# A change to a kernel

A Trainium2 kernel in raw Bass. Each change is traced through the code before it is run; then its result is given, and at the end why.

## The inputs

From the reference program:

~~~python
D_MODEL = 1024
BATCH = 1
SEQ = 512
DEPTH = 1
CHUNK = 64
EPS = 1e-6
GMLP_BLOCK = 128
GMLP_GROUPS = 4
GMLP_GROUP_DIM = 128
GMLP_WIDTH = GMLP_GROUPS * GMLP_GROUP_DIM
HG_HEADS = 8
HG_DK = 128
HG_DV = D_MODEL // HG_HEADS
HG_WIDTH = HG_HEADS * HG_DK
HG_VWIDTH = HG_HEADS * HG_DV
N_BRANCH = 2
D_FF = 4 * D_MODEL
IN_SPLITS = (GMLP_WIDTH, GMLP_WIDTH, HG_WIDTH, HG_WIDTH, HG_VWIDTH, HG_VWIDTH, D_MODEL, D_MODEL)
IN_COLS = sum(IN_SPLITS)
DEPTH_2 = 2
N_A = DEPTH_2 // 2
N_B = DEPTH_2 - N_A
N_HEADS = 16
HEAD_DIM = D_MODEL // N_HEADS
CONV_W = 3
D_FF_2 = 2816
Q_BLOCK = 128
_drawn_inputs = setup_inputs
def setup_inputs(seed=0):
    out = dict(first_inputs(seed))
    for name, value in second_inputs(seed + 1).items():
        if name != "x":
            out[name + "_2"] = value
    return out
def setup_inputs(seed=0):
    import zlib
    import numpy as np
    out = dict(_drawn_inputs(seed))
    spreads = {}
    factors = {'gmlp_ln_g': 3.265,
     'gmlp_ln_b': 8.0,
     'gmlp_bs': 2.757,
     'hg_norm_g': 2.942,
     'attn_norm_2': 3.383,
     'ffn_norm_2': 5.384,
     'kv_norm_2': 28.985,
     'k_norm_2': 31.997,
     'q_norm_2': 27.439}
    for name, (base, spread) in spreads.items():
        noise = np.random.default_rng([zlib.crc32(name.encode()), seed]).standard_normal(out[name].shape)
        drawn = base * np.exp(spread * noise) if base else spread * noise
        out[name] = __import__('jax').numpy.asarray(drawn.astype(out[name].dtype))
    for name, factor in factors.items():
        out[name] = (out[name] * factor).astype(out[name].dtype)
    return out
~~~

## The kernel

This version passes the check below. Parts that the changes do not touch are left out, as marked.

~~~python
from contextlib import ExitStack, contextmanager
import numpy as np
import concourse.bass as bass
from concourse import mybir
P = 128
SEQ = 512
D = 1024
DT = D // P
GROUPS = 4
HEADS_H = 8
D_FF1 = 4 * D
FF1_CHUNKS = D_FF1 // D
D_FF2 = 2816
FF2_TILES = D_FF2 // P
FF2_CHUNKS = (8, 8, 6)
HEADS_A = 16
HEAD_DIM = 64
EPS = 1e-6
BLK = SEQ // P
HALVES = (64, 32, 16, 8, 4, 2, 1)
LEVELS = len(HALVES)
NEG = -1e30
EXP_AND_LOG = 6
# ... lines 24 to 32 stand in the diff
        ORDER += [("heads", 4 * _h + i) for i in range(4)]
    ORDER += FILL.get(_h, [])
for _name, _n in [("upa", 8), ("upb", 8), ("out1", 8), ("ff1", 64), ("conv_b", 8), ("conv_ch", 16), ("out2", 8),
                  ("ffn_0", 68), ("k", 8), ("v", 8), ("f", 1), ("qg", 16), ("out3", 8), ("ffn_1", 68)]:
    ORDER += [(_name, i) for i in range(_n)]
AT = {key: i for i, key in enumerate(ORDER)}
START = {name: i for (name, n), i in AT.items() if n == 0}
N_PANELS = len(ORDER)
LEVEL_GROUPS = ((0, 1), (2, 3), (4, 5), (6,))
GROUPS_L = len(LEVEL_GROUPS)
CONST_COLS, PARAM_COLS = {}, {}
_at = 0
for _name, _n in [("ident", P), ("ones", P), ("halves", P), ("minus", P), ("neg", P), ("reset", SEQ),
                  ("levels", LEVELS * P // 2), ("onehot", HEADS_A), ("eps", 1)]:
    CONST_COLS[_name] = (_at, _n)
    _at += _n
N_CONST = _at
_at = 0
for _name, _n in [("norm_mix", DT), ("norm_ffn", DT), ("final_norm", DT), ("attn_0", DT), ("attn_1", DT),
                  ("ffn_0", DT), ("ffn_1", DT), ("kv", DT), ("hg_norm", 1), ("k_norm", 1), ("q_norm", 1),
                  ("b_f", 1), ("a_conv", 3 * DT), ("conv_0", 3 * FF2_TILES), ("conv_1", 3 * FF2_TILES)]:
    PARAM_COLS[_name] = (_at, _n)
    _at += _n
N_PARAM = _at
R_MIX, R_HEAD, R_FFN, R_FINAL, R_ATTN0, R_FFN0, R_ATTN1, R_K, R_Q, R_FFN1 = 0, 1, 9, 10, 11, 12, 13, 14, 22, 30
S_MIX, S_FFN, S_FFN0, S_ATTN1, S_FFN1 = range(5)
X_MIX, X_FFN, X_ATTN0, X_FFN0, X_KV, X_Q, X_FFN1 = range(7)
HID_HEADS, HID_MIX, HID_FF1, HID_CONV, HID_FFN0, HID_ATTN, HID_FFN1 = 0, 8, 16, 48, 56, 78, 86
# ... lines 61 to 69 left out
def build(nc, xT, panels, const, param, rows, ws, outT):
    F, R, BF = mybir.dt.float32, mybir.dt.float32r, mybir.dt.bfloat16
# ... lines 72 to 74 left out
    with ctx:
# ... lines 76 to 83 left out
        x_hi = sb("x_hi", [P, DT, SEQ], R)
        x_lo = sb("x_lo", [P, DT, SEQ], R)
        hid_hi = sb("hid_hi", [P, DT, SEQ], R)
        hid_lo = sb("hid_lo", [P, DT, SEQ], R)
        gm_hi = sb("gm_hi", [P, GROUPS, SEQ], R)
        gm_lo = sb("gm_lo", [P, GROUPS, SEQ], R)
# ... lines 90 to 95 left out
        arena = sb("arena", [P, ARENA])
        def c(name):
            a, n = CONST_COLS[name]
            return consts[:, a:a + n]
        def gain(name, i=0):
            a, _ = PARAM_COLS[name]
            return params[:, a + i:a + i + 1]
        used = [0]
        def take(*shape):
            n = int(np.prod(shape))
            a = used[0]
            used[0] += n
            assert used[0] <= ARENA, used[0]
            v = arena[:, a:a + n]
            if len(shape) == 2:
                v = v.rearrange("p (a n) -> p a n", a=shape[0])
            return v
        squares = take(2, SEQ)
        sum_sq = take(SEQ)
        o_sq, o_inv, o_tmp = squares[:, 0, :], squares[:, 1, :], sum_sq
        common = used[0]
        y = take(DT, SEQ)
        after_y = used[0]
        zu, zv, gb = x[:, 0:GROUPS, :], x[:, GROUPS:DT, :], x
        rows_sb, ws_sb, vn = y[:, 0:3, :], y[:, 3, :].rearrange("p (a n) -> p a n", a=GROUPS), y[:, 4:8, :]
        ln_stats, ln_mv = take(BLK, 6), take(BLK, 2)
        ln_root, ln_inv = take(BLK), take(BLK)
        after_ln = used[0]
        used[0] = after_ln
        qk = take(2 + LEVELS, SEQ)
        first_sq = qk[:, 0:DT, :]
        z, za, g, cum = take(SEQ), take(SEQ), take(SEQ), take(SEQ)
        q, k, vT, silu_o = take(SEQ), take(SEQ), take(SEQ), take(SEQ)
        z_o = take(SEQ)
        v_nat, k_nat, scores = take(BLK, P), take(BLK - 1, P), take(BLK, P)
        state = k_nat
        chunk_decay = take(BLK)
        used[0] = after_y
        gy = take(2, SEQ)
        used[0] = after_y
        relu = take(2, SEQ)
        relu_sq = take(2, SEQ)
        used[0] = common
        conv_b = take(DT, SEQ)
        padded = take(2, SEQ + 2)
        conv_c, conv_t, conv_u, conv_o = take(2, SEQ), take(2, SEQ), take(2, SEQ), take(2, SEQ)
        assert used[0] <= ARENA - 2 * SEQ
        used[0] = ARENA - 2 * SEQ
        inv_final, sum_sq_2 = take(SEQ), take(SEQ)
        used[0] = common
        k_all, v_all = take(DT, SEQ), take(DT, SEQ)
        attn_common = used[0]
        k_raw, v_raw, k_sq = take(2, SEQ), take(2, SEQ), take(2, SEQ)
        k_inv = take(SEQ)
        used[0] = attn_common
        OFF_P = [0, 128, 384, 768]
        OFF_T = [0, 512, 896, 1152]
        prob, prob_t = take(1280), take(1280)
        gate, gate_l = take(2, SEQ), take(SEQ)
        q_raw, q_n, q_sq = take(SEQ), take(SEQ), take(SEQ)
        q_inv = q_sq
        key_bias, o_all = take(SEQ), take(SEQ)
        log_c, log_pick = squares[:, 0, :], squares[:, 1, :]
        logit, logit_a = prob[:, 0:SEQ], prob[:, SEQ:2 * SEQ]
        row_max, row_neg, row_sum, row_inv = take(BLK), take(BLK), take(BLK), take(BLK)
# ... lines 161 to 164 left out
        evicted = sem("evicted")
# ... lines 166 to 180 left out
        f_log, f_k, k_done, q_log, q_arg, q_sig, q_done, o_log, o_arg, o_sig, o_gate = (sem(n) for n in (
            "f_log", "f_k", "k_done", "q_log", "q_arg", "q_sig", "q_done", "o_log", "o_arg", "o_sig", "o_gate"))
# ... lines 183 to 187 left out
        spans_done, decays_done, keys_decayed, queries_decayed = (sem(n) for n in (
            "spans_done", "decays_done", "keys_decayed", "queries_decayed"))
        o_made, o_squared, y_b, cum_done = sem("o_made"), sem("o_squared"), sem("y_b"), sem("cum_done")
# ... lines 191 to 233 left out
        def _(pool):
# ... lines 235 to 242 left out
            def decay_keys(h, tiles):
                for n in tiles:
                    if n == 0:
                        pool.wait_ge(k_done, h + 1)
                        nc.gpsimd.tensor_tensor(qk[:, 0, :], qk[:, 0, :], k[:, :], ALU.mult).then_inc(keys_decayed, 1)
                        continue
                    half = HALVES[n - 1]
                    lv = qk[:, 1 + n, :].rearrange("p (b s h) -> p b s h", s=2, h=half)[:, :, 0, :]
                    kv = k[:, :].rearrange("p (b s h) -> p b s h", s=2, h=half)[:, :, 0, :]
                    nc.gpsimd.tensor_tensor(lv, lv, kv, ALU.mult).then_inc(keys_decayed, 1)
            for p in range(S["heads"] + FEED):
                low(p)
            for h in range(HEADS_H):
# ... lines 256 to 258 left out
                pool.wait_ge(decays_done, h * 4 + 1)
                decay_keys(h, [0])
                low(p + 4)
                pool.wait_ge(decays_done, h * 4 + 2)
                decay_keys(h, [1, 2, 3, 4])
                low(p + 5)
                pool.wait_ge(decays_done, h * 4 + 3)
                decay_keys(h, [5, 6, 7])
                for e in range(len(FILL.get(h, []))):
                    low(p + 6 + e)
            for p in range(AT["gb", 4] + FEED, N_PANELS):
                low(p)
        @block.scalar
        def _(act):
            steps = Steps(act, act_steps)
            def high(p):
                if p >= N_PANELS:
                    return
                act.wait_ge(w_in[p % RING], 16 * (p // RING + 1))
                if p >= RING:
                    act.wait_ge(made, p - RING + 1)
                nc.scalar.copy(w_hi[:, p % RING, :], w_raw[:, p % RING, :]).then_inc(w_high, 1)
# ... lines 281 to 293 left out
            def log_sigmoid_part(dst, src, done):
                steps.done(nc.scalar.activation(dst, src, ACT.Abs))
                steps.wait()
                steps.done(nc.scalar.activation(dst, dst, ACT.Exp, scale=-1.0))
                steps.wait()
                nc.scalar.activation(dst, dst, ACT.Ln, bias=1.0).then_inc(done, 1)
# ... lines 300 to 303 left out
            def split_x(m, name):
                split(x_hi[:, m, :], x[:, m, :], gain(name, m)).then_inc(x_high, 1)
            act.wait_ge(param_in, 16)
            for m in range(DT):
                act.wait_ge(x_in[m], 16)
                split_x(m, "norm_mix")
                if m == 0 or m == 6:
                    high(m // 6)
# ... lines 312 to 314 left out
            for m in range(8):
                high(m + 2)
# ... lines 317 to 326 left out
            def split_gmlp():
                for gr in range(GROUPS):
                    act.wait_ge(y_a, gr + 1)
                    split(gm_hi[:, gr, :], zu[:, gr, :]).then_inc(gm_high, 1)
            def head(h, a):
                p = AT["heads", 4 * h] if h is not None else AT["gb", 4]
                high(p + 2)
                if h is not None:
                    act.wait_ge(evicted, p + 1)
                    log_sigmoid_part(za[:, :], z[:, :], f_log)
# ... lines 337 to 346 left out
                        act.wait_ge(diag_made, a + 1)
                        act.wait_ge(keys_decayed, a * (LEVELS + 1) + (LEVELS + 1))
                    nc.scalar.activation(k[:, :], za[:, :], ACT.Exp).then_inc(k_done, 1)
                if a is not None:
                    act.wait_ge(o_arg, a + 1)
                    nc.scalar.activation(z_o[:, :], z_o[:, :], ACT.Exp).then_inc(o_sig, 1)
                high(p + 3)
                if h is not None:
                    act.wait_ge(evicted, p + 2)
                    act.wait_ge(k_done, h + 1)
                    log_sigmoid_part(za[:, :], z[:, :], q_log)
                high(p + 4)
                if h is not None:
                    act.wait_ge(q_arg, h + 1)
                    nc.scalar.activation(za[:, :], za[:, :], ACT.Exp).then_inc(q_sig, 1)
                    act.wait_ge(spans_done, h * 3 + 1)
                    nc.scalar.activation(qk[:, 0, :], qk[:, 0, :], ACT.Exp).then_inc(decays_done, 1)
                if h == 1:
                    split_gmlp()
                high(p + 5)
                if h is not None:
                    act.wait_ge(spans_done, h * 3 + 2)
                    nc.scalar.activation(qk[:, 2:6, :], qk[:, 2:6, :], ACT.Exp).then_inc(decays_done, 1)
                if a is not None:
                    act.wait_ge(o_made, a + 1)
                    nc.scalar.activation(o_sq[:, :], ps[:, 7, :], ACT.Square).then_inc(o_squared, 1)
                if h is not None:
                    act.wait_ge(spans_done, h * 3 + 3)
                    nc.scalar.activation(qk[:, 6:, :], qk[:, 6:, :], ACT.Exp).then_inc(decays_done, 1)
                    nc.scalar.activation(qk[:, 1, :], cum[:, :], ACT.Exp)
                    nc.scalar.activation(chunk_decay[:, :], cum[:, P - 1:SEQ:P], ACT.Exp).then_inc(decays_done, 1)
                if a is not None:
                    root(R_HEAD + a, ps[:, 2, :], 1.0 / P, o_inv[:, :])
                if h is not None:
                    for e in range(len(FILL.get(h, []))):
                        high(p + 6 + e)
                if a is not None:
                    act.wait_ge(y_b, a + 1)
                    split(hid_hi[:, a, :], o_tmp[:, :]).then_inc(hid_high, 1)
                if h is not None:
                    act.wait_ge(evicted, p + 4)
                    log_sigmoid_part(z_o[:, :], silu_o[:, :], o_log)
            load_exp_and_log()
            for h in range(HEADS_H):
                head(h, h - 1 if h > 0 else None)
            head(None, HEADS_H - 1)
            for m in range(DT):
                act.wait_ge(evicted, AT["ga", m] + 1)
                nc.scalar.activation(y[:, m, :], y[:, m, :], ACT.Sigmoid).then_inc(gate_a, 1)
                high(S["upa"] + m + 2)
            for m in range(DT):
                act.wait_ge(evicted, AT["gb", m] + 1)
                nc.scalar.activation(gb[:, m, :], gb[:, m, :], ACT.Sigmoid).then_inc(gate_b, 1)
                high(S["upb"] + m + 2)
            for m in range(DT):
                act.wait_ge(y_mixed, m + 1)
                act.wait_ge(made, S["out1"])
                split(hid_hi[:, m, :], y[:, m, :]).then_inc(hid_high, 1)
            def residual(p0, s, name):
                for m in range(DT):
                    high(p0 + m + FEED)
                    act.wait_ge(evicted, p0 + m + 1)
                    square_x(s, m)
                    if name:
                        split_x(m, name)
            residual(S["out1"], S_FFN, "norm_ffn")
            def ff1_up(ch):
                p0 = S["ff1"] + 16 * ch
                for m in range(DT):
                    high(p0 + m + FEED)
                    if ch == 0 and m == 0:
                        stream_root(R_FFN)
                    act.wait_ge(hid_raw, 8 * ch + (m + 1))
                    split(hid_hi[:, m, :], relu_sq[:, m % 2, :]).then_inc(hid_high, 1)
            for ch in range(FF1_CHUNKS):
                ff1_up(ch)
                if ch < FF1_CHUNKS - 1:
                    for m in range(DT):
                        high(S["ff1"] + 16 * ch + 8 + m + FEED)
            for m in range(DT):
                p = S["ff1"] + 16 * FF1_CHUNKS - 8 + m
                high(p + FEED)
# ... lines 429 to 438 left out
            for m in range(DT):
                high(S["conv_b"] + m + FEED)
# ... lines 441 to 445 left out
            for m in range(DT):
                p = S["conv_ch"] + 2 * m
                high(p + FEED)
                high(p + FEED + 1)
# ... lines 450 to 452 left out
            def ffn(l):
# ... lines 454 to 456 left out
                for n, size in enumerate(FF2_CHUNKS):
                    for m in range(size):
                        p = p0 + 2 * m
                        high(p + FEED)
# ... lines 461 to 465 left out
                        high(p + FEED + 1)
# ... lines 467 to 472 left out
                    else:
                        for m in range(DT):
                            high(p0 + m + FEED)
# ... lines 476 to 481 left out
            for m in range(DT):
                high(S["k"] + m + FEED)
# ... lines 484 to 489 left out
            for m in range(DT):
                high(S["v"] + m + FEED)
# ... lines 492 to 495 left out
            high(S["f"] + FEED)
# ... lines 497 to 519 left out
            def pair(m, a):
                p = S["qg"] + 2 * m if m is not None else None
                if m is not None:
                    high(p + FEED)
# ... lines 524 to 531 left out
                if m is not None:
                    high(p + FEED + 1)
                if a is not None:
                    softmax(2 * a + 1)
                if m is not None:
                    root(R_Q + m, ps[:, 7, :], 1.0 / HEAD_DIM, q_inv[:, :])
                    act.wait_ge(evicted, p + 2)
                    log_sigmoid_part(gate_l[:, :], gate[:, m % 2, :], gate_log)
# ... lines 540 to 550 left out
            high(S["out3"] + FEED)
            pair(None, DT - 1)
            for m in range(DT):
                if m > 0:
                    high(S["out3"] + m + FEED)
# ... lines 556 to 560 left out
        def _(dve):
# ... lines 562 to 570 left out
            def scale_out(dst, p):
                wait_made(p)
                return v.tensor_tensor(dst, bank(p), inv_rms[:, :], ALU.mult)
# ... lines 574 to 589 left out
            def low_x(n, m, name):
                dve.wait_ge(x_high, 8 * n + m + 1)
                v.scalar_tensor_tensor(x_lo[:, m, :], x[:, m, :], gain(name, m), x_hi[:, m, :].bitcast(F),
                                       ALU.mult, ALU.subtract).then_inc(x_low, 1)
# ... lines 594 to 618 left out
            for m in range(8):
                scale_out(zu[:, m, :] if m < 4 else zv[:, m - 4, :], m).then_inc(evicted, 1)
            lng, lnb, bs = rows_sb[:, 0, :], rows_sb[:, 1, :], rows_sb[:, 2, :]
            def layer_norm(b):
                link(v.tensor_scalar(vn[:, b, :], ps[:, 2 + b, :], ln_mv[:, b, 0:1], ln_inv[:, b:b + 1],
                                     ALU.subtract, ALU.mult))
                link(v.tensor_tensor(vn[:, b, :], vn[:, b, :], lng, ALU.mult))
# ... lines 626 to 635 left out
            def gmlp_out(gr):
                dve.wait_ge(mixed, gr + 1)
                bias = bs[:, gr * P:(gr + 1) * P].unsqueeze(1).broadcast_to([P, BLK, P])
                v.tensor_tensor(zv[:, gr, :].rearrange("p (b n) -> p b n", b=BLK),
                                ps[:, 2 + gr, :].rearrange("p (b n) -> p b n", b=BLK),
                                bias, ALU.add).then_inc(mixed_read, 1)
                dve.wait_ge(mixed_read, gr + 1)
                v.tensor_tensor(zu[:, gr, :], zu[:, gr, :], zv[:, gr, :], ALU.mult).then_inc(y_a, 1)
            def low_gmlp(gr):
                dve.wait_ge(gm_high, gr + 1)
                v.tensor_tensor(gm_lo[:, gr, :], zu[:, gr, :], gm_hi[:, gr, :].bitcast(F),
                                ALU.subtract).then_inc(gm_low, 1)
            def take_levels(gr, a):
                if gr == 0 and a > 0:
                    dve.wait_ge(o_made, a)
                dve.wait_ge(level_made, a * GROUPS_L + (gr + 1))
                lv = c("levels").bitcast(mybir.dt.int32)
                for at, n in enumerate(LEVEL_GROUPS[gr]):
                    half = HALVES[n]
                    got = ps[:, 4 + gr % 2, at * 2 * P:(at + 1) * 2 * P]
# ... lines 656 to 664 left out
                if gr == 1:
# ... lines 666 to 671 left out
            def states(a):
                dve.wait_ge(kv_made, a + 1)
                link(v.tensor_copy(state[:, 0, :], ps[:, 3, 0:P]))
                for n in range(1, BLK - 1):
                    ins = v.scalar_tensor_tensor(state[:, n, :], state[:, n - 1, :], chunk_decay[:, n:n + 1],
                                                 ps[:, 3, n * P:(n + 1) * P], ALU.mult, ALU.add)
# ... lines 678 to 680 left out
            def span(n):
                if n == 0:
                    last = cum[:, P - 1:SEQ:P].unsqueeze(2).broadcast_to([P, BLK, P])
                    return v.tensor_tensor(qk[:, 0, :].rearrange("p (b n) -> p b n", b=BLK), last,
                                           cum[:, :].rearrange("p (b n) -> p b n", b=BLK), ALU.subtract)
                half = HALVES[n - 1]
                lv = qk[:, 1 + n, :].rearrange("p (b s h) -> p b s h", s=2, h=half)
                cu = cum[:, :].rearrange("p (b s h) -> p b s h", s=2, h=half)
                mid = cu[:, :, 0, half - 1:half].broadcast_to([P, SEQ // (2 * half), half])
                v.tensor_tensor(lv[:, :, 0, :], mid, cu[:, :, 0, :], ALU.subtract)
                return v.tensor_tensor(lv[:, :, 1, :], cu[:, :, 1, :], mid, ALU.subtract)
            def decay_queries(tiles):
                for n in tiles:
                    half = HALVES[n - 1]
                    lv = qk[:, 1 + n, :].rearrange("p (b s h) -> p b s h", s=2, h=half)[:, :, 1, :]
                    qv = q[:, :].rearrange("p (b s h) -> p b s h", s=2, h=half)[:, :, 1, :]
                    v.tensor_tensor(lv, lv, qv, ALU.mult).then_inc(queries_decayed, 1)
            def fill_out(p):
                name, m = ORDER[p]
                scale_out(y[:, m, :] if name == "ga" else gb[:, m, :], p).then_inc(evicted, 1)
            def head(h, a):
                p = AT["heads", 4 * h] if h is not None else AT["gb", 4]
                if h is not None:
                    if a is not None:
                        dve.wait_ge(q_done, h)
                    scale_out(z[:, :], p).then_inc(evicted, 1)
                    if h == 0:
                        gmlp_stats()
                    if a is not None:
                        take_levels(0, a)
                        dve.wait_ge(cum_done, h)
                    dve.wait_ge(f_log, h + 1)
                    link(v.scalar_tensor_tensor(g[:, :], z[:, :], 0.0, za[:, :], ALU.min, ALU.subtract))
                    v.tensor_tensor(za[:, :], g[:, :], z[:, :], ALU.subtract).then_inc(f_k, 1)
                else:
                    fill_out(p)
                    take_levels(0, a)
                if a is not None:
                    dve.wait_ge(o_log, a + 1)
                    v.scalar_tensor_tensor(z_o[:, :], silu_o[:, :], 0.0, z_o[:, :], ALU.min,
                                           ALU.subtract).then_inc(o_arg, 1)
                if h is not None:
                    v.tensor_tensor_scan(cum[:, :], c("reset"), g[:, :], 0.0, ALU.mult, ALU.add).then_inc(cum_done, 1)
                if h == 0:
                    gmlp_norm()
                if a is not None:
                    take_levels(1, a)
                    dve.wait_ge(o_sig, a + 1)
                    v.tensor_tensor(silu_o[:, :], silu_o[:, :], z_o[:, :], ALU.mult).then_inc(o_gate, 1)
                if h is not None:
                    dve.wait_ge(k_done, h + 1)
                    scale_out(z[:, :], p + 1).then_inc(evicted, 1)
                else:
                    fill_out(p + 1)
                if a is not None:
                    states(a)
                    take_levels(2, a)
                if h is not None:
                    dve.wait_ge(q_log, h + 1)
                    v.scalar_tensor_tensor(za[:, :], z[:, :], 0.0, za[:, :], ALU.min, ALU.subtract).then_inc(q_arg, 1)
                if a is not None:
                    take_levels(3, a)
                if h is not None:
                    dve.wait_ge(q_sig, h + 1)
                    if a is not None:
                        dve.wait_ge(diag_made, a + 1)
                    v.tensor_tensor(q[:, :], z[:, :], za[:, :], ALU.mult).then_inc(q_done, 1)
                    dve.wait_ge(cum_done, h + 1)
                    if a is not None:
                        dve.wait_ge(turned_k, a + 1)
                    span(0).then_inc(spans_done, 1)
                    for n in range(1, 4):
                        span(n)
                    span(4).then_inc(spans_done, 1)
                    if a is not None:
                        dve.wait_ge(turned_v, a + 1)
                    scale_out(vT[:, :], p + 2).then_inc(evicted, 1)
                    for n in range(5, LEVELS):
                        span(n)
                    span(LEVELS).then_inc(spans_done, 1)
                    dve.wait_ge(q_done, h + 1)
                    dve.wait_ge(decays_done, h * 4 + 2)
                    decay_queries([1, 2, 3, 4])
                    dve.wait_ge(decays_done, h * 4 + 3)
                    decay_queries([5, 6, 7])
                else:
                    fill_out(p + 2)
                if h == 1:
                    for gr in range(GROUPS):
                        low_gmlp(gr)
                if a is not None:
                    wait_root(R_HEAD + a)
                    link(v.scalar_tensor_tensor(o_tmp[:, :], ps[:, 7, :], gain("hg_norm"), o_inv[:, :],
                                                ALU.mult, ALU.mult))
                    dve.wait_ge(o_gate, a + 1)
                    v.tensor_tensor(o_tmp[:, :], o_tmp[:, :], silu_o[:, :], ALU.mult).then_inc(y_b, 1)
                if h is not None:
                    if a is not None:
                        dve.wait_ge(y_b, a + 1)
                    scale_out(silu_o[:, :], p + 3).then_inc(evicted, 1)
                    dve.wait_ge(decays_done, h * 4 + 4)
                    v.tensor_tensor(qk[:, 1, :], qk[:, 1, :], q[:, :], ALU.mult).then_inc(queries_decayed, 1)
                else:
                    fill_out(p + 3)
                if a is not None:
                    low_hid(a + (HID_HEADS + 1), a, o_tmp[:, :])
                if h == 0:
                    for gr in range(GROUPS):
                        gmlp_out(gr)
                if h is not None:
                    for e in range(len(FILL.get(h, []))):
                        fill_out(p + 4 + e)
            v.memset(scores[:, :, :], 0.0).then_inc(scores_clear, 1)
            dve.wait_ge(scores_clear, 1)
            for h in range(HEADS_H):
                head(h, h - 1 if h > 0 else None)
            head(None, HEADS_H - 1)
            for m in range(DT):
                wait_made(S["upa"] + m)
                dve.wait_ge(gate_a, m + 1)
                v.tensor_tensor(y[:, m, :], y[:, m, :], bank(S["upa"] + m), ALU.mult).then_inc(evicted, 1)
            for m in range(DT):
                p = S["upb"] + m
                wait_made(p)
                dve.wait_ge(gate_b, m + 1)
                v.tensor_tensor(gy[:, m % 2, :], gb[:, m, :], bank(p), ALU.mult).then_inc(evicted, 1)
                dve.wait_ge(evicted, p + 1)
                v.tensor_tensor(y[:, m, :], y[:, m, :], gy[:, m % 2, :], ALU.add).then_inc(y_mixed, 1)
            for m in range(DT):
                low_hid(HID_MIX + m + 1, m, y[:, m, :])
            residual(S["out1"], S_FFN, X_FFN, "norm_ffn")
            def ff1_up(ch):
                p0 = S["ff1"] + 16 * ch
                for m in range(DT):
                    if ch == 0 and m == 0:
                        wait_root(R_FFN)
                    scale_out(relu[:, m % 2, :], p0 + m).then_inc(evicted, 1)
                    dve.wait_ge(evicted, p0 + (m + 1))
                    v.scalar_tensor_tensor(relu_sq[:, m % 2, :], relu[:, m % 2, :], 0.0, relu[:, m % 2, :],
                                           ALU.max, ALU.mult).then_inc(hid_raw, 1)
                    low_hid(8 * ch + (HID_FF1 + m + 1), m, relu_sq[:, m % 2, :])
            for ch in range(FF1_CHUNKS):
                ff1_up(ch)
# ... lines 824 to 843 left out
            link(v.tensor_tensor(sum_sq_2[:, :], ps[:, 6, :], inv_final[:, :], ALU.mult))
            v.tensor_tensor(sum_sq_2[:, :], sum_sq_2[:, :], inv_final[:, :], ALU.mult).then_inc(mean_2, 1)
            wait_root(R_ATTN0)
            link(v.tensor_tensor(inv_rms[:, :], inv_rms[:, :], inv_final[:, :], ALU.mult))
            for m in range(DT):
                scale_out(conv_b[:, m, :], S["conv_b"] + m).then_inc(evicted, 1)
                steps.done(v.tensor_tensor(x[:, m, :], x[:, m, :], inv_final[:, :], ALU.mult))
            steps.wait()
            def convolve(dst, src, taps):
                link(v.tensor_scalar(dst, src[:, 2:SEQ + 2], taps[2], None, ALU.mult))
                link(v.scalar_tensor_tensor(dst, src[:, 1:SEQ + 1], taps[1], dst, ALU.mult, ALU.add))
                return v.scalar_tensor_tensor(dst, src[:, 0:SEQ], taps[0], dst, ALU.mult, ALU.add)
            for m in range(DT):
                p, j = S["conv_ch"] + 2 * m, m % 2
                scale_out(conv_c[:, j, :], p).then_inc(evicted, 1)
                scale_out(conv_t[:, j, :], p + 1).then_inc(evicted, 1)
                dve.wait_ge(evicted, p + 2)
                link(v.tensor_tensor(padded[:, j, 2:SEQ + 2], conv_c[:, j, :], conv_t[:, j, :], ALU.mult))
                link(convolve(conv_u[:, j, :], padded[:, j, :], [gain("a_conv", m + t * DT) for t in range(3)]))
                v.tensor_tensor(conv_o[:, j, :], conv_u[:, j, :], conv_b[:, m, :],
                                ALU.mult).then_inc(hid_raw, 1)
                low_hid(m + (HID_CONV + 1), m, conv_o[:, j, :])
            residual(S["out2"], S_FFN0, X_FFN0, "ffn_0")
            def ffn(l):
# ... lines 868 to 871 left out
                for n, size in enumerate(FF2_CHUNKS):
                    for m in range(size):
                        p, j = p0 + 2 * m, m % 2
                        scale_out(padded[:, j, 2:SEQ + 2], p).then_inc(evicted, 1)
# ... lines 876 to 878 left out
                        scale_out(conv_t[:, j, :], p + 1).then_inc(evicted, 1)
                        dve.wait_ge(evicted, p + 2)
                        dve.wait_ge(silu_done, m + (l * FF2_TILES + t0 + 1))
                        v.tensor_tensor(conv_o[:, j, :], conv_u[:, j, :], conv_t[:, j, :],
                                        ALU.mult).then_inc(hid_raw, 1)
# ... lines 884 to 896 left out
            def norm_k(m):
                wait_root(R_K + m)
                v.scalar_tensor_tensor(k_all[:, m, :], k_raw[:, m % 2, :], gain("k_norm"), k_inv[:, :],
                                       ALU.mult, ALU.mult).then_inc(k_normed, 1)
            for m in range(DT):
                if m >= 2:
                    dve.wait_ge(k_normed, m - 1)
                scale_out(k_raw[:, m % 2, :], S["k"] + m).then_inc(evicted, 1)
                if m > 0:
                    norm_k(m - 1)
            for m in range(DT):
                if m >= 2:
                    dve.wait_ge(v_spread, m - 1)
                scale_out(v_raw[:, m % 2, :], S["v"] + m).then_inc(evicted, 1)
# ... lines 911 to 917 left out
            v.tensor_tensor(logit[r16, :], ps[r16, p % 2, :], inv_rms[r16, :], ALU.mult).then_inc(evicted, 1)
# ... lines 919 to 921 left out
            v.scalar_tensor_tensor(logit_a[r16, :], logit[r16, :], -1.0, logit[r16, :], ALU.mult,
# ... lines 923 to 925 left out
            v.tensor_scalar(q_gain[:, :], gain("q_norm"), HEAD_DIM ** -0.5, None, ALU.mult)
# ... lines 927 to 929 left out
            link(v.tensor_tensor_scan(log_c[r16, :], consts[r16, a1:a1 + 1].broadcast_to([HEADS_A, SEQ]), logit[r16, :], 0.0,
                                      ALU.mult, ALU.add))
            def pick(t):
# ... lines 933 to 935 left out
                v.tensor_scalar(log_pick[r16, :], log_c[r16, :], consts[r16, hot + t:hot + t + 1], None,
                                ALU.mult).then_inc(picked, 1)
            def maxima(t):
# ... lines 939 to 941 left out
                for b in range(BLK):
# ... lines 943 to 948 left out
                    v.tensor_scalar(row_neg[:, b:b + 1], row_max[:, b:b + 1], -1.0, None,
                                    ALU.mult).then_inc(maxed, 1)
            def scale_prob(t):
                dve.wait_ge(exped, t + 1)
                link(v.reciprocal(row_inv[:, :], row_sum[:, :]))
                for b in range(BLK):
                    at = prob[:, OFF_P[b]:OFF_P[b] + P * (b + 1)]
                    v.tensor_scalar(at, at, row_inv[:, b:b + 1], None, ALU.mult).then_inc(scaled, 1)
# ... lines 957 to 961 left out
            def take_output(t, side, par):
# ... lines 963 to 965 left out
                return v.tensor_tensor(o_all[rows_, :], ps[rows_, bk, :], gate[rows_, par, :], ALU.mult)
            def pair(m, a):
# ... lines 968 to 972 left out
                if m is not None:
                    scale_out(q_raw[:, :], p).then_inc(evicted, 1)
# ... lines 975 to 978 left out
                if m is not None:
                    wait_root(R_Q + m)
                    v.scalar_tensor_tensor(q_n[:, :], q_raw[:, :], q_gain[:, :], q_inv[:, :],
                                           ALU.mult, ALU.mult).then_inc(q_normed, 1)
                    pick(2 * m)
                    scale_out(gate[:, m % 2, :], p + 1).then_inc(evicted, 1)
# ... lines 985 to 1001 left out
        def _(pe):
            def product(p, hi, lo, tiles=DT, ready=None, done=None, part=None):
                j = p % RING
                part = part or (0, tiles)
                if part[0] == 0:
                    pe.wait_ge(w_low, p + 1)
                    if p >= 2:
                        pe.wait_ge(evicted, p - 1)
                for kt in range(*part):
                    if ready is not None:
                        pe.wait_ge(ready, done + (kt + 1))
                    wh, wl = w_hi[:, j, kt * P:(kt + 1) * P], w_lo[:, j, kt * P:(kt + 1) * P]
                    o = ps[:, p % 2, :]
                    nc.tensor.matmul(o, wh, hi[:, kt, :], start=(kt == 0), stop=False)
                    nc.tensor.matmul(o, wh, lo[:, kt, :], start=False, stop=False)
                    ins = nc.tensor.matmul(o, wl, hi[:, kt, :], start=False, stop=(kt == tiles - 1))
                if part[1] == tiles:
                    ins.then_inc(made, 1)
# ... lines 1020 to 1026 left out
            def linear(p0, n, hi, lo, ready, done, tiles=DT, stream=None):
                for m in range(n):
                    product(p0 + m, hi, lo, tiles, ready if m == 0 else None, done)
                    if m == 0 and stream is not None:
                        stream_sums(stream)
            linear(S["zu"], 8, x_hi, x_lo, x_low, 8 * X_MIX, stream=S_MIX)
            def turn_zv(b):
                pe.wait_ge(gelu_done, 8)
                for gr in range(GROUPS):
                    ins = nc.tensor.transpose(ps[:, 2 + b, gr * P:(gr + 1) * P],
                                              zv[:, gr, b * P:(b + 1) * P], c("ident"))
                ins.then_inc(v_turned, 1)
            def mix():
                pe.wait_ge(ws_masked, 1)
                pe.wait_ge(v_normed, BLK)
                for gr in range(GROUPS):
                    for b in range(BLK):
                        ins = nc.tensor.matmul(ps[:, 2 + gr, b * P:(b + 1) * P], vn[:, b, gr * P:(gr + 1) * P],
                                               ws_sb[:, gr, :], start=True, stop=True)
                    ins.then_inc(mixed, 1)
            def turns(a):
# ... lines 1048 to 1050 left out
                else:
                    pe.wait_ge(mixed_read, GROUPS)
                for b in range(BLK):
                    ins = nc.tensor.transpose(ps[:, 2, b * P:(b + 1) * P], vT[:, b * P:(b + 1) * P], c("ident"))
# ... lines 1055 to 1058 left out
                for b in range(BLK - 1):
                    ins = nc.tensor.transpose(ps[:, 3, b * P:(b + 1) * P], qk[:, 0, b * P:(b + 1) * P], c("ident"))
# ... lines 1061 to 1069 left out
            def levels(gr, a):
                if gr == 0:
                    pe.wait_ge(keys_decayed, a * (LEVELS + 1) + (LEVELS + 1))
                    pe.wait_ge(queries_decayed, a * (LEVELS + 1) + LEVELS)
                if gr >= 2 or a > 0:
                    pe.wait_ge(level_taken, a * GROUPS_L + (gr - 1))
                for at, n in enumerate(LEVEL_GROUPS[gr]):
                    half = HALVES[n]
                    rows_ = half if n == 0 else P
                    for b in range(BLK):
                        lv = qk[:, 2 + n, b * P:(b + 1) * P]
                        later = lv.rearrange("p (s t h) -> p s t h", t=2, h=half)[:, :, 1, :]
                        to = at * 2 * P + b * (P // 2)
                        ins = nc.tensor.matmul(ps[0:rows_, 4 + gr % 2, to:to + P // 2], lv[:, 0:rows_], later,
# ... lines 1084 to 1092 left out
            def outputs(a):
                if a > 0:
                    pe.wait_ge(y_b, a)
                pe.wait_ge(states_done, a + 1)
                pe.wait_ge(queries_decayed, a * (LEVELS + 1) + (LEVELS + 1))
                pe.wait_ge(level_taken, a * GROUPS_L + GROUPS_L)
                for b in range(BLK):
                    at = slice(b * P, (b + 1) * P)
                    ins = nc.tensor.matmul(ps[:, 7, at], v_nat[:, b, :], scores[:, b, :], start=True, stop=(b == 0))
                    if b > 0:
                        ins = nc.tensor.matmul(ps[:, 7, at], state[:, b - 1, :], qk[:, 1, at], start=False, stop=True)
                ins.then_inc(o_made, 1)
            def output_sums(a):
                pe.wait_ge(o_squared, a + 1)
                sums(2, c("ones"), o_sq[:, :])
            def head(h, a):
                p = AT["heads", 4 * h] if h is not None else AT["gb", 4]
                product(p, x_hi, x_lo)
                if h == 0:
                    for b in range(BLK):
                        turn_zv(b)
                if a is not None:
                    turns(a)
                    levels(0, a)
                product(p + 1, x_hi, x_lo, part=(0, 4))
                if a is not None:
                    levels(1, a)
                product(p + 1, x_hi, x_lo, part=(4, DT))
                if a is not None:
                    chunk_kv(a)
                    levels(2, a)
                product(p + 2, x_hi, x_lo, part=(0, 4))
                if a is not None:
                    levels(3, a)
                product(p + 2, x_hi, x_lo, part=(4, DT))
                product(p + 3, x_hi, x_lo, part=(0, 4))
                if a is not None:
                    outputs(a)
                product(p + 3, x_hi, x_lo, part=(4, DT))
                if a is not None:
                    output_sums(a)
                if h == 0:
                    mix()
                if h is not None:
                    for e in range(len(FILL.get(h, []))):
                        product(p + 4 + e, x_hi, x_lo)
            for h in range(HEADS_H):
                head(h, h - 1 if h > 0 else None)
            head(None, HEADS_H - 1)
            linear(S["upa"], DT, gm_hi, gm_lo, gm_low, 0, tiles=GROUPS)
            linear(S["upb"], DT, hid_hi, hid_lo, hid_low, HID_HEADS)
            linear(S["out1"], DT, hid_hi, hid_lo, hid_low, HID_MIX)
            for ch in range(FF1_CHUNKS):
                p0 = S["ff1"] + 16 * ch
                linear(p0, DT, x_hi, x_lo, x_low if ch == 0 else None, 8 * X_FFN, stream=S_FFN if ch == 0 else None)
                linear(p0 + 8, DT, hid_hi, hid_lo, hid_low, 8 * ch + HID_FF1)
            for m in range(DT):
                product(S["conv_b"] + m, x_hi, x_lo, DT, x_low if m == 0 else None, 8 * X_ATTN0)
                if m == 0:
                    pe.wait_ge(final_sum, 2 * DT)
                    sums(7, c("ones"), sum_sq[:, :])
                    sums(6, c("ones"), sum_sq_2[:, :])
            linear(S["conv_ch"], 2 * DT, x_hi, x_lo, None, None)
            linear(S["out2"], DT, hid_hi, hid_lo, hid_low, HID_CONV)
            def ffn(l):
                p0, t0 = S[f"ffn_{l}"], 0
                for n, size in enumerate(FF2_CHUNKS):
                    linear(p0, 2 * size, x_hi, x_lo, x_low if n == 0 else None, 8 * (X_FFN1 if l else X_FFN0),
                           stream=(S_FFN1 if l else S_FFN0) if n == 0 else None)
                    p0 += 2 * size
                    linear(p0, DT, hid_hi, hid_lo, hid_low, (HID_FFN1 if l else HID_FFN0) + t0, tiles=size)
                    p0 += DT
                    t0 += size
            ffn(0)
            def k_sums(m):
                pe.wait_ge(k_squared, m + 1)
                pe.wait_ge(sums_read, R_K + m)
# ... lines 1170 to 1178 left out
            for m in range(DT):
                product(S["k"] + m, x_hi, x_lo, DT, x_low if m == 0 else None, 8 * X_KV)
# ... lines 1181 to 1184 left out
            for m in range(DT):
                product(S["v"] + m, x_hi, x_lo)
# ... lines 1187 to 1190 left out
            product(S["f"], x_hi, x_lo)
# ... lines 1192 to 1231 left out
            def pair(m, a):
# ... lines 1233 to 1236 left out
                if m is None:
                    product(S["out3"], hid_hi, hid_lo, DT, hid_low, HID_ATTN, part=(0, 4))
                if m is not None:
                    product(p, x_hi, x_lo, DT, x_low if m == 0 else None, 8 * X_Q)
# ... lines 1241 to 1246 left out
                if m is None:
                    product(S["out3"], hid_hi, hid_lo, DT, hid_low, HID_ATTN, part=(4, 7))
                if m is not None:
                    product(p + 1, x_hi, x_lo, part=(0, 4))
# ... lines 1251 to 1254 left out
                    product(p + 1, x_hi, x_lo, part=(4, DT))
# ... lines 1256 to 1274 left out
            product(S["out3"], hid_hi, hid_lo, DT, hid_low, HID_ATTN, part=(7, DT))
# ... lines 1276 to 1296 left out
def lay_out(i):
    w_in = i["w_in"][0]
    g = GROUPS * P
    zu, zv, zq, zf, zi, zo, ga, gb = (by_panel(w) for w in np.split(w_in, np.cumsum(
# ... lines 1301 to 1321 left out
    stacks = {"zu": zu, "zv": zv, "ga": ga, "upa": by_panel(i["w_up_a"][0]), "heads": heads, "gb": gb,
# ... lines 1323 to 1357 left out
~~~

## The check

Each version is built for the chip and then run in the instruction-level simulator with its race detector on. The run must end, and the outputs must be finite and agree with the reference within bounds. A version can fail by a data race, a semaphore race, a deadlock, NaN or inf, wrong values, a read of memory that it has not written, or a refusal by the build. The simulator fills memory that was never written with NaN and refuses most reads of bytes that still belong to an earlier tile. The race detector takes semaphore waits and drains, with what follows from them, as order. Queue order serves between TensorE's matmuls and transposes, except in the row-tile case below; on another engine it does not order a compute instruction's write after an earlier compute instruction's read, whatever the distance. It also counts as data races, when nothing orders them, two engines on one PSUM bank and 32-partition quadrant, reads included; two matmuls from different row tiles of one tiling mode into one bank and quadrant; and two Pool instructions in which different Q7 cores both read or both write the same 16 partitions, the cores being counted from each operand's start partition. A wait on an engine's compute instruction covers its earlier compute instructions. Most reads of SBUF or PSUM bytes last written under another tensor's name are refused, padding included.

## Change 1, to the kernel above

~~~diff
--- before.py
+++ after.py
@@ -24,9 +24,7 @@
 ARENA = 16400
 RING = 3
 FEED = 2
-FILL = {1: [("ga", 0), ("ga", 1)], 2: [("ga", 2), ("ga", 3)], 3: [("ga", 4), ("ga", 5)],
-        4: [("ga", 6), ("ga", 7)], 5: [("gb", 0)], 6: [("gb", 1)], 7: [("gb", 2), ("gb", 3)],
-        8: [("gb", 4), ("gb", 5), ("gb", 6), ("gb", 7)]}
+FILL = {0: [("ga", i) for i in range(8)], 7: [("gb", i) for i in range(4)], 8: [("gb", i) for i in range(4, 8)]}
 ORDER = [("zu", i) for i in range(4)] + [("zv", i) for i in range(4)]
 for _h in range(HEADS_H + 1):
     if _h < HEADS_H:
~~~

### Trace

1. The single hunk replaces `FILL`. `ga` 0..7 now all follow head 0 (before: two per head after heads 1 to 4). `gb` 0..3 follow head 7 (before: heads 5, 6, 7). `gb` 4..7 stay at key 8. This alters `ORDER`, `AT`, `START`, panel positions, ring slots `p % 3`, banks `p % 2`, and when `y` and `gb` (which is `x`) are written. No instruction text changes.

2. Positions: zu/zv take 0..7, head 0 takes 8..11, ga 12..19, head 1 20..23, head 2 24..27, up to head 7 at 44..47. Then gb 0..3 are 48..51, gb 4..7 are 52..55, and upa starts at 56. Each ga and gb index appears once, so `N_PANELS` is unchanged. `AT["gb", 4]` = 52 and gb 4..7 are contiguous, as `head(None, ...)` with `fill_out(p)`..`fill_out(p + 3)` requires.

3. Does each split run once, in order? In ACT's head 0 (p=8), high covers 10..13, then `high(p + 6 + e)` covers 14..21. Head 1 (p=20) begins with high(22) and ends at 25; head 2 begins at 26. Head 7 (p=44) ends at 53; the None head covers 54..57, and `S["upa"] + m + 2` begins at 58. There is no gap. On Pool, head 0 ends at low(21) and head 7 at low(53); the tail starts at `AT["gb", 4] + FEED` = 54. The opening lines of each Pool head are left out; the printed p+4, p+5 and p+6+e fit the same chain.

4. Does the DVE overwrite live bytes of `y` in head 0? `y` holds `rows_sb` (0..2), `ws_sb` (3) and `vn` (4..7). The ga fills now land soon after the mix. PE runs `mix()` before the fill products, and DVE runs `gmlp_out(0..3)` before `fill_out(12)`. The last `dve.wait_ge(mixed, gr + 1)` is mixed >= 4, after PE's final reads of `vn` and `ws_sb`.

5. The own-queue case remains: `bs` is y row 2, read by the DVE add, and ga 2 overwrites that row. Queue order would not suffice for this write after read. The add carries `.then_inc(mixed_read, 1)`, and `dve.wait_ge(mixed_read, gr + 1)` follows it, reaching 4 for gr=3. A wait on that instruction also covers the older `lng`/`lnb` reads. The rows are free.

6. Can y be disturbed between head 0 and the sigmoid? Head scratch begins at `after_y`/`after_ln`, `o_tmp` and `o_sq` lie below `common`, and `gy` starts at `after_y`. The ga values survive until ACT waits on `evicted, AT["ga", m] + 1` (13..20).

7. gb 0..3 overwrite `zu`. The last readers are `split_gmlp` and `low_gmlp`, both in head 1; `low_gmlp` waits `gm_high`, and the DVE has many later self-covering waits such as `q_done` before head 7. The write moves later than before for gb 0 and 1, which is the safer direction.

8. Do eight fills in head 0 deadlock? ACT high(21) waits made >= 19, thus product 18, which waits evicted >= 17. The DVE must evict 12..16 first. Its head 0 path needs `decays_done` 4, which ACT issues before its fill highs, and mixed 4, which PE issues before product 12. The DVE needs `o_log` only in head 1. Pool low(14..21) follow only decay work already enabled. No cycle forms.

9. Heads 1 to 6 now have no fill after them. Did a fill provide an order? For h to h+1, DVE's z write waits `q_done`; ACT's za write waits evicted p'+1, a DVE instruction later than the last `za` read. `silu_o` is guarded by `y_b`; ACT writes `qk[:, 1, :]` and `chunk_decay` after `o_made`. Product p' waits evicted p'-1, which is p+3 of the previous head. `outputs` waits `y_b` a. None of these names a fill. The wait at the start of `turns` for bank 2 is left out and cannot be checked.

10. Could parity matter? Heads now all start at even p, while odd starts occurred before. Writer and reader both use `p % 2` for banks, against fixed banks 2..7, so either parity is consistent. Monotone counts on `made` and `evicted` keep their order because PE and DVE both walk 12..19 and 48..55 identically.

11. Every place closes. The riskiest new access is the ga write over `rows_sb`/`ws_sb`/`vn` right after the mix, closed by `dve.wait_ge(mixed, gr + 1)` and `dve.wait_ge(mixed_read, gr + 1)`. What remains is the left-out lines of `turns`, Pool and `lay_out`. The forecast is a pass.

Verdict before the run: it passes the check (chance of passing: 88 in 100).

### Result

The version deadlocked.

~~~text
DeadlockException: Deadlock detected!
simulate(): machine quiescent with 51 timeline(s) still parked — deadlock:
  core 0 I-1055: parked on SemWait { wait: SyncWait { sync_type: semaphore, id: 103, ant_name: Some("w_high"), wait_mode: sem_ge_imm, wait_value: Some(54), wait_reg: None }, receive_overhead_ns: 8 }
  core 0 I-174: parked on SemWait { wait: SyncWait { sync_type: semaphore, id: 104, ant_name: Some("w_low"), wait_mode: sem_ge_imm, wait_value: Some(54), wait_reg: None }, receive_overhead_ns: 0 }
  core 0 I-2526: parked on SemWait { wait: SyncWait { sync_type: semaphore, id: 105, ant_name: Some("made"), wait_mode: sem_ge_imm, wait_value: Some(51), wait_reg: None }, receive_overhead_ns: 8 }
  core 0 I-5274: parked on SemWait { wait: SyncWait { sync_type: semaphore, id: 122, ant_name: Some("hid_high"), wait_mode: sem_ge_imm, wait_value: Some(7), wait_reg: None }, receive_overhead_ns: 7 }
[cut]
~~~

## Trying a fix

In DVE's head 7, `low_hid` waits `hid_high` >= 7. ACT supplies the seventh `split` only after `high(50)` to `high(53)`; `high(53)` waits `made` >= 51. Product 50 waits `evicted` >= 49, panel 48's eviction, which DVE makes in `fill_out(48)`, after `low_hid`. That closes the cycle. Pool's `low(53)` likely owns `w_high` >= 54, a load likely `w_low` >= 54; the message is cut, so PE's wait is unseen. Three fills fit and the fourth does not; the new `FILL` gives head 7 four. Step 8 tried only head 0, which has no `a`. With DVE's order as it is, the split must not depend on a fill product that needs panel 48's eviction. It needs only `y_b`, reachable once `root` is done, so it belongs before the fill `high` calls, keeping all four fills.

~~~diff
--- before.py
+++ after.py
@@ -376,10 +376,9 @@
                 if a is not None:
                     root(R_HEAD + a, ps[:, 2, :], 1.0 / P, o_inv[:, :])
+                    act.wait_ge(y_b, a + 1)
+                    split(hid_hi[:, a, :], o_tmp[:, :]).then_inc(hid_high, 1)
                 if h is not None:
                     for e in range(len(FILL.get(h, []))):
                         high(p + 6 + e)
-                if a is not None:
-                    act.wait_ge(y_b, a + 1)
-                    split(hid_hi[:, a, :], o_tmp[:, :]).then_inc(hid_high, 1)
                 if h is not None:
                     act.wait_ge(evicted, p + 4)
~~~

DVE reaches `y_b` from `root` and `o_gate`, without a fill panel, so the seventh split comes before `high(53)`. DVE then passes `low_hid` and evicts 48, which releases product 50. Counts and the order of splits stay, and `z_o` is still written after the `y_b` wait. The new risk is ACT waiting earlier for `y_b`; its inputs are already under way. A race hidden by the deadlock, in left-out `turns` or Pool lines, remains possible but less likely. Chance of passing: 87 in 100.

The patched version passed the check.

The pass confirms that ACT's `split` behind the fill `high` calls closed the cycle; the patched version was not run on a chip. It cures the fault and keeps the new `FILL` whole. It gives up ACT's copies of fill panels ahead of the `y_b` wait. Moving `fill_out(p + 4)` before the DVE's `low_hid` would also break the loop. That `low_hid` waits on `hid_high` rests on a left-out body.

## Why change 1 failed

The rule comes from the code's in-order waits: a ring-fed `high` must not need an eviction that the DVE makes only after a count which ACT raises later. Before the change, heads with both `h` and `a` set had at most two fills; `high(p + 7)` needs only product p+4, hence eviction through panel p+2. A chip would hang too: the Trainium skill's page on debugging hangs lists unsatisfiable semaphore waits as a cause.

The trace in hindsight. Step 8 asked the right question but of head 0 only, where `a` is None and neither `low_hid` nor the ACT `split` of `hid_hi` runs. Its numbers hold there. Head 7 also grew, from two fills to four, and no step ran its waits. Step 3 computed that head 7's `high` calls reach panel 53, but checked coverage alone. Putting p = 44, e = 3 through `act.wait_ge(made, p - RING + 1)`, `pe.wait_ge(evicted, p - 1)` and the DVE order of `low_hid` before `fill_out(p + 4 + e)` would have shown the cycle.

Step 9's "p+3 of the previous head" holds as the value of the count; it covers panels through p+2, and is false if read as panel p+3. Step 11's "Every place closes" is false, because no step ran head 7's waits.

To carry over. When a loop of ring-fed fills grows, compute for the last trip which eviction its ring wait needs, in each head that grew. Check that the evicting engine does not first wait for something the feeding engine issues after that loop.
